# A change to a kernel

A Trainium2 kernel in raw Bass. Each change is traced through the code before it is run; then its result is given, and at the end why.

## The inputs

From the reference program:

~~~python
D_MODEL = 1024
BATCH = 1
SEQ = 256
DEPTH = 2
N_MEM = 256
HEAD_DIM = 64
ROPE_THETA = 500000.0
ROPE_FRACTION = 4
RMS_EPS = 1e-6
NEG_INF = -1e30
TINY = 1e-20
DSA_HEADS = 8
DSA_IDX_HEADS = 8
DSA_IDX_DIM = 32
DSA_TOPK = 256
DSA_QBLOCK = 128
MOBA_HEADS = 8
MOBA_BLOCK = 256
MOBA_TOPK = 3
MOBA_QBLOCK = 32
NSA_HEADS = 16
NSA_GROUPS = 4
NSA_CMP_LEN = 32
NSA_CMP_STRIDE = 16
NSA_SEL_LEN = 64
NSA_SEL_TOPK = 16
NSA_WINDOW = 512
NSA_QBLOCK = 32
NSA_FORCE = 1e4
MEM_HEADS = 4
MEM_HEAD_DIM = 128
D_FF = ((8 * D_MODEL + 3 * 256 - 1) // (3 * 256)) * 256
AB_SIZES = (DSA_HEADS * HEAD_DIM, HEAD_DIM, HEAD_DIM, DSA_IDX_HEADS * DSA_IDX_DIM, DSA_IDX_DIM, DSA_IDX_HEADS, MOBA_HEADS * HEAD_DIM, MOBA_HEADS * HEAD_DIM, MOBA_HEADS * HEAD_DIM)
AB_WIDTH = sum(AB_SIZES)
AB_MIX_WIDTH = (DSA_HEADS + MOBA_HEADS) * HEAD_DIM
C_SIZES = (NSA_HEADS * HEAD_DIM,) + (NSA_GROUPS * HEAD_DIM,) * 6 + (NSA_HEADS * 3,)
C_WIDTH = sum(C_SIZES)
C_MIX_WIDTH = NSA_HEADS * HEAD_DIM
def setup_inputs(seed=0):
    out = dict(first_inputs(seed))
    for name, value in second_inputs(seed + 1).items():
        if name != "x":
            out[name + "_2"] = value
    return out
def setup_inputs(seed=0):
    import zlib
    import numpy as np
    out = dict(_drawn_inputs(seed))
    spreads = {}
    factors = {'norm_mem': 8.0,
     'norm_mem_src': 8.0,
     'dsa_q_norm': 8.0,
     'dsa_k_norm': 8.0,
     'moba_q_norm': 8.0,
     'moba_k_norm': 6.549,
     'nsa_q_norm': 8.0,
     'nsa_kcmp_norm': 8.0,
     'nsa_ksel_norm': 8.0,
     'nsa_kwin_norm': 8.0,
     'nsa_cmp_pos_k': 8.0,
     'mem_q_norm': 8.0,
     'mem_k_norm': 8.0,
     'norm1_g_2': 3.481,
     'pool_scale_2': 8.0,
     'conv_b_2': 14.545,
     'rg_b_r_2': 44.74,
     'rg_b_i_2': 64.0,
     'norm2_g_2': 12.571,
     'router_group_b_2': 28.091,
     'router_expert_b_2': 44.747,
     'norm_f_g_2': 8.164}
    for name, (base, spread) in spreads.items():
        noise = np.random.default_rng([zlib.crc32(name.encode()), seed]).standard_normal(out[name].shape)
        drawn = base * np.exp(spread * noise) if base else spread * noise
        out[name] = jnp.asarray(drawn.astype(out[name].dtype))
    for name, factor in factors.items():
        out[name] = (out[name] * factor).astype(out[name].dtype)
    return out
~~~

## The kernel

This version passes the check below. Parts that the changes do not touch are left out, as marked.

~~~python
from contextlib import ExitStack
import math
import numpy as np
import concourse.bass as bass
from concourse import mybir
F32 = mybir.dt.float32
F32R = mybir.dt.float32r
I32 = mybir.dt.int32
ALU = mybir.AluOpType
ACT = mybir.ActivationFunctionType
AX = mybir.AxisListType.X
P = 128
T = 256
C = T // P
D = 1024
KC = D // P
# ... lines 17 to 24 left out
HEADS_SQUARED = ("a", "bq", "bk", "mk0", "memq0", "memq0b", "keys", "q0", "q1", "mk1", "memq1", "memq1b")
# ... lines 26 to 55 left out
        self.unit, self.units, self.pair, self.last = unit, -(-k // 4), pair, last
        self.end = unit + self.units
        self.done_act, self.done_dve = done_act, done_dve
# ... lines 59 to 61 left out
        self.slabs, self.loads, self.width, self.dmas = [], [], [], []
        self.act = self.dve = 0
        self.turns, self.turn_act, self.turn_dve = 0, [0], [0]
        self.turn_in_scores = set()
        self.items = self.outs = self.emptied = 0
    def product(self, w, width, k=KC, evac="both", first=0, pair=None):
        out = []
        for c0 in range(first, first + width, 512):
            n = min(512, first + width - c0)
            self.act += evac == "both"
            self.dve += 1 if evac == "both" else 2
            pair = (self.slabs[-1].pair + 1 if self.slabs else 0) % 2 if pair is None or out else pair
            last = next((v for v in reversed(self.slabs) if v.pair == pair), None)
            s = Slab(w, c0, n, k, evac, len(self.width), pair, last, self.act, self.dve)
            self.slabs.append(s)
            self.loads.append(s)
            self.width += [min(4, k) * n] * s.units
            self.dmas += [1] * s.units
            out.append(s)
        return out
# ... lines 82 to 105 left out
        batch = self.turns
# ... lines 107 to 109 left out
        run = Run(n, per, self.item(n), self.outs, batch, self.emptied, tiles)
# ... lines 111 to 124 left out
        self.first, self.last = 2, n - 1
class Experts:
    def __init__(self, base):
        self.base, self.end = base, base + 6 * N_RUN
# ... lines 129 to 137 left out
        self.prob, self.masked, self.probt = tiles
        self.n, self.per, self.first, self.outs, self.batch, self.banks = n, per, first, outs, batch, banks
class Branch:
    def __init__(self, q, k, nk, bias, v, out):
        self.q, self.k, self.nk, self.bias, self.v, self.out = q, k, nk, bias, v, out
class Item:
    def __init__(self, branches, scale, weight=None, first=None):
        self.branches, self.scale, self.weight, self.first = branches, scale, weight, first
        self.at = (0, branches[0].nk)
        self.width = branches[0].nk + branches[1].nk
def build(nc, a, out):
    ctx = ExitStack()
    with ctx:
# ... lines 151 to 155 left out
        def flag(name):
            if name not in flags:
                flags[name] = sem(name)
            return flags[name]
# ... lines 160 to 163 left out
        ahi, alo = sb("ahi", [P, KC, T], F32R), sb("alo", [P, KC, T], F32R)
        bhi, blo = sb("bhi", [P, KC, T], F32R), sb("blo", [P, KC, T], F32R)
        z = sb("z", [P, 9216])
        feat = sb("feat", [P, 5120])
# ... lines 168 to 186 left out
        row_scale, half_scale, half_scale2 = (sb(n, [P, C]) for n in ("row_scale", "half_scale", "half_scale2"))
        mem_scale = sb("mem_scale", [P, C])
        q_sum, q_y, q_t, q_u = (sb(n, [P, 2 * C])[:, :] for n in ("q_sum", "q_y", "q_t", "q_u"))
# ... lines 190 to 203 left out
        psum = [ctx.enter_context(nc.psum_tensor(f"bank{i}", [P, 512], F32)) for i in range(8)]
        G, TB, SCB = psum[0:4], psum[4:6], psum[6:8]
# ... lines 206 to 213 left out
        hi_done, lo_done, unit_used = (sem(n) for n in ("hi_done", "lo_done", "unit_used"))
        slab_act, slab_dve = sem("slab_emptied_act"), sem("slab_emptied_dve")
        turned, turn_act, turn_dve = sem("turned"), sem("turn_emptied_act"), sem("turn_emptied_dve")
        scored, item_masked, exped = sem("scored"), sem("item_masked"), sem("exped")
        item_weighed, prob_scaled, pved = sem("item_weighed"), sem("prob_scaled"), sem("pved")
        heads_hi, heads_lo = sem("heads_hi"), sem("heads_lo")
# ... lines 220 to 227 left out
        L = [{}, {}]
# ... lines 229 to 368 left out
        def last_bank(c, n):
            return TB[n] if c else y_bank(N_GRP + 1, n)
        def rows_of(t_, g):
            return t_[:, :, P * (g % 2):P * (g % 2) + P]
        def bank_of(s, c):
# ... lines 374 to 379 stand in the diff
            return SCB[0] if c == 0 else G[2 * (1 - L[1]["vg"][0].pair)]
        def key_blocks(v, half_):
            return v[DH * half_:DH * half_ + DH, 0:P].rearrange("p (b a n) -> p b a n", b=2, a=2)[:, :, half_, :]
        def pair(view, first):
# ... lines 384 to 409 left out
        JOBSM = [pair(ZM, P * i) for i in range(4)]
# ... lines 411 to 421 left out
        def items0():
            out_ = []
            for q0, k0, one_key, bias, v0, dv, chunk in ((2048, 3072, False, causal, BV, DH, 4), (1024, 768, True, dsa_bias, AV, 0, 0)):
                for h in range(8):
                    r = slice(DH * (h % 2), DH * (h % 2) + DH)
                    branches = []
                    for c in range(C):
                        nk = P * (c + 1)
# ... lines 430 to 435 left out
        def items1():
            out_ = []
            for h0 in (0, 2, 8, 10):
                for h, c in [(h0 + i + (4 + (i ^ 1) - i if second else 0), c) for i in range(2) for c in range(C) for second in range(2)]:
                    (jq, half_), g = place1(h), h // 4
                    r = slice(DH * half_, DH * half_ + DH)
                    nk, q = P * (c + 1), 2048 + T * jq + P * c
                    branches = [Branch(feat[r, q:q + P], keys[r, T * (g // 2):T * (g // 2) + nk], nk, causal[:, c, 0:nk],
# ... lines 444 to 449 left out
        def items_mem(l):
            return [Item([Branch(feat[:, T * h + P * c:T * h + P * (c + 1)], memk[l][:, h, :], T, zero[:, :],
                                 [memv[l][:, b, P * h:P * h + P] for b in range(C)],
                                 G[h // 2][:, T * (h % 2) + P * c:T * (h % 2) + P * c + P]) for c in range(C)], P ** -0.5)
                    for h in range(4)]
        mem_q_scale = s_t[:, 48:56].rearrange("p (c h) -> p c h", c=C)
        mem_bias = s_u[:, 48:56].rearrange("p (h c) -> p h c", c=C)
        mem_max = s_y[:, 48:56].rearrange("p (h c) -> p h c", c=C)
# ... lines 458 to 466 left out
        def _(sp):
# ... lines 468 to 495 left out
            def load_slab(s):
                for i in range(s.units):
                    u, nk, part = s.unit + i, min(4, s.k), s.order[i]
# ... lines 499 to 598 left out
        def _(pool):
# ... lines 600 to 614 left out
                                        base=P * c - (CMP_LEN - 1), pattern=[[-CMP_STRIDE, 1]], channel_multiplier=1))
            for t in range(16):
                ins = pool.memset(numbers[:, t:t + 1], 1.0 / (t + 1))
            ins.then_inc(flag("masks_ready"), 1)
# ... lines 619 to 625 stand in the diff
                    step(pool.tensor_tensor(q_t, q_y, q_y, ALU.mult))
                    step(pool.tensor_tensor(q_u, q_t, q_sum, ALU.mult))
                    step(pool.tensor_scalar(q_u, q_u, 1.5, None, ALU.add))
# ... lines 629 to 637 stand in the diff
                    for n in range(2):
                        nk = it.branches[n].nk
                        pn = p_[:, it.at[n]:it.at[n] + nk]
                        inv = item_inv[:, 2 * t + n:2 * t + n + 1]
                        if it.weight is None:
                            ins = pool.tensor_tensor(pn, pn, inv.broadcast_to([P, nk]), ALU.mult)
                        else:
                            ins = pool.tensor_scalar(pn, pn, inv, it.weight[:, n:n + 1], ALU.mult, ALU.mult)
                    ins.then_inc(prob_scaled, 1)
# ... lines 647 to 670 left out
            pool.wait_ge(slab_act, L[0]["in"][1].done_act)
            pool.wait_ge(slab_dve, L[0]["in"][1].done_dve)
# ... lines 673 to 679 left out
            ins.then_inc(flag("qk_ready0"), 1)
            for n, v, first, g in ((1, vq, 20, N_BQ), (2, vk, 36, N_BK)):
                pool.wait_ge(flag("head_scales"), n + 1)
                norm_heads(v, first, [(v, g)]).then_inc(flag("qk_ready0"), 1)
# ... lines 684 to 690 stand in the diff
            pool.memset(KCT, 0.0)
            pool.memset(POST_GROUP, 0.0).then_inc(flag("cmp_cleared"), 1)
            pool.wait_ge(flag("keys_normed"), 1)
            keys_ = ((heads(Z1, KSEL, 4, DH), N_KS), (heads(Z1, KWIN, 4, DH), N_KW))
            for v, g in keys_:
                ins = pool.tensor_tensor(v, v, gains[:, g, :].unsqueeze(1).unsqueeze(1).broadcast_to([P, C, 4, DH]), ALU.mult)
# ... lines 697 to 700 left out
            for n, last in ((0, L[1]["q0turn"] + 2), (1, L[1]["q1turn2"] + 1)):
                pool.wait_ge(flag("q_plain1"), n + 1)
                pool.wait_ge(turned, last)
                rope(heads(Z1, NQ + 512 * n, 8, DH), ROPET1).then_inc(flag("q_roped1"), 1)
# ... lines 705 to 711 stand in the diff
            pool.wait_ge(turn_act, plan.turn_act[N["uturn"] + 6])
            for g, w in enumerate(POOL_WINDOWS):
                p_, src, span = POOLT[:, g, :], UPT[:, g, :], 1
                cur = src
                while span < w:
                    nxt = pool_sum[0] if cur is not pool_sum[0] else pool_sum[1]
# ... lines 718 to 729 left out
            pool.wait_ge(slab_dve, N["out"][0].done_dve)
# ... lines 731 to 777 left out
        def _(act):
            step = Chain(act, act_step)
            at = [0]
# ... lines 781 to 795 left out
            def product(slabs, dst, src=bank_of, scale=True, ahead=2):
                for s in slabs:
                    split_to(s.end + ahead)
                    if s.evac == "both":
                        act.wait_ge(unit_used, s.end)
                        act.activation(dst(s, 0), src(s, 0), ACT.Copy, scale=row_scale[:, 0:1] if scale is True else scale
                                       ).then_inc(slab_act, 1)
            def to_t(base, batches, gain, dst):
                for b in batches:
                    act.wait_ge(turned, base + b + 1)
                    bank = turn_bank(base + b)
                    for n in range(2):
                        k = 2 * b + n
                        ins = act.activation(dst[:, k, :], bank[:, T * n:T * n + T], ACT.Copy,
                                             scale=gain(k) if callable(gain) else gain)
                    ins.then_inc(turn_act, 1)
            def squares(src, tag, scratch=2048, first=0):
                for c in range(C):
                    ins = act.activation(z[:, scratch + D * c:scratch + D * c + D], src[:, c, :], ACT.Square,
                                         accum_out=sumsq[:, first + c:first + c + 1])
# ... lines 816 to 825 left out
            def attention(items, run, banks, apart=False, between=None):
                n, per = run.n, run.per
                def exp_item(i):
                    it, g = items[i], run.first + i
# ... lines 830 to 832 left out
                    for m in range(2):
                        a_, b_ = it.at[m], it.at[m] + it.branches[m].nk
                        ins = act.activation(run.prob[g % 4][:, a_:b_], run.masked[g % 2][:, a_:b_], ACT.Exp, scale=-1.0,
                                             bias=item_min[:, 2 * i + m:2 * i + m + 1],
                                             accum_out=item_sum[:, 2 * i + m:2 * i + m + 1])
                    ins.then_inc(exped, 1)
                for t in range(0, n + 8, 2):
                    if t >= 8 and (t - 6) % per == 0:
                        k = banks[(t - 6) // per - 1]
                        act.wait_ge(pved, run.outs + t - 6)
                        act.activation(head_rows(k, apart)[0], G[k][:, :].rearrange("p (k t) -> p k t", k=2),
                                       ACT.Copy).then_inc(heads_hi, 1)
                    if t < n:
                        exp_item(t)
                    if 0 <= t - 4 < n:
                        i = t - 3
                        act.wait_ge(turned, run.batch + i + 1)
                        if i >= 2:
                            act.wait_ge(pved, run.outs + i - 1)
                        w = items[i].width
                        act.activation(run.probt[1][:, 0:w], TB[(run.batch + i) % 2][:, 0:w], ACT.Copy).then_inc(turn_act, 1)
# ... lines 854 to 856 left out
                        between(t)
            def mem_attention(run, banks):
                for t in range(8):
                    if t < 4:
# ... lines 861 to 867 stand in the diff
                    i = t - 3
                    if 0 <= i < 4 and i % 2:
                        act.wait_ge(turned, run.batch + i + 1)
                        if i >= 2:
                            act.wait_ge(pved, run.outs + i - 1)
                        act.activation(run.probt[1], TB[(run.batch + i) % 2][:, :], ACT.Copy).then_inc(turn_act, 1)
                    if t >= 5 and t % 2:
                        k = banks[(t - 5) // 2]
                        act.wait_ge(pved, run.outs + t - 3)
                        act.activation(ahi[:, 2 * k:2 * k + 2, :], G[k][:, :].rearrange("p (k t) -> p k t", k=2),
                                       ACT.Copy).then_inc(heads_hi, 1)
            def ff_up_out(b, j, static=True):
                for c in range(C):
                    if c == 0:
                        act.wait_ge(unit_used, ff_gu_unit(j))
                        if not static or ff_n(j) >= 1:
                            act.wait_ge(ff_silu, ff_n(j))
                    act.activation(silu[:, c, 0, :], up_bank(b, j, c)[:, 0:FB], ACT.Tanh, scale=half_scale[:, c:c + 1]).then_inc(ff_tanh, 1)
            def ff_hidden(j, dst=FHI):
                act.wait_ge(ff_turned, ff_n(j) + 1)
                act.activation(dst, SCB[0][:, :].rearrange("p (f t) -> p f t", f=2), ACT.Copy).then_inc(ff_hi, 1)
# ... lines 889 to 998 left out
            for l in range(2):
# ... lines 1000 to 1006 left out
                if l == 0:
# ... lines 1008 to 1039 left out
                    def relu(i):
                        g, nk = s["index"] + i, P * (i // 8 + 1)
# ... lines 1042 to 1065 left out
                else:
# ... lines 1067 to 1108 left out
                    def compressed(t):
# ... lines 1110 to 1115 left out
                        if t == 12:
                            v = M[1]["v"]
                            act.wait_ge(unit_used, v.end)
                            act.activation(memv[1][:, 0, :], bank_of(v, 0), ACT.Copy, scale=mem_scale[:, 0:1]).then_inc(slab_act, 1)
# ... lines 1120 to 1122 left out
                act.wait_ge(slab_dve, M[l]["kv"][-1].done_dve)
                act.activation(zv(4944, 512), memk_rows[l], ACT.Square).then_inc(flag("heads_squared"), 1)
# ... lines 1125 to 1130 left out
                act.wait_ge(slab_dve, s["out"][-1].done_dve)
                squares(x, f"memq{l}")
                zm = lambda s_, c: ZM[:, c, s_.c0:s_.c0 + 256]
                product(s["mq"][0:1], zm, scale=1.0)
                for b in range(2):
                    act.wait_ge(turned, M[l]["kturn"] + 2)
                    act.activation(memo[:, 2048 * l + 512 * b:2048 * l + 512 * b + 512],
# ... lines 1138 to 1152 stand in the diff
                to_t(s["fturn"], range(2), gain_of(G_FFN[l]), bhi)
                product(s["mo"][1:2], None)
                to_t(s["fturn"], range(2, 4), gain_of(G_FFN[l]), bhi)
                act.wait_ge(slab_dve, s["mo"][-1].done_dve)
                squares(x, f"ffn{l}")
                split_to(at[0] + 1)
                act.wait_ge(flag("rows_scaled"), ROWS_SCALED.index(f"ffn{l}") + 1)
# ... lines 1160 to 1165 left out
            act.wait_ge(flag("rows_scaled"), ROWS_SCALED.index("mix2") + 1)
            for n in range(5):
                product(N["in"][n:n + 1], lambda s_, c: ZA[:, n, c, :])
                if n == 3:
                    act.wait_ge(flag("minus_abs_lambda"), 1)
                    act.activation(LAM[:, 1, :], LAM[:, 1, :], ACT.Exp).then_inc(flag("exp_lambda"), 1)
# ... lines 1172 to 1175 left out
            for k in range(8):
# ... lines 1177 to 1184 left out
                bank = TB[(N["gturn"] + k) % 2]
# ... lines 1186 to 1225 left out
            for n in range(2):
                for c in range(C):
                    act.wait_ge(slab_dve, N["out"][n].done_dve - 1 + c)
                    part = zv(2048, D)[:, c, 512 * n:512 * n + 512]
# ... lines 1230 to 1241 left out
            for n in range(2):
                for c in range(C):
                    act.wait_ge(scatter_added, 4 * N_GRP + 2 * n + c + 1)
                    part = zv(2048, D)[:, c, 512 * n:512 * n + 512]
# ... lines 1246 to 1248 left out
            act.wait_ge(flag("rows_scaled"), ROWS_SCALED.index("final") + 1)
            for n in range(2):
                half = XN[:, 0, 512 * n:512 * n + 512]
                act.activation(half, half, ACT.Copy, scale=row_scale[:, 0:1]).then_inc(flag("out_ready0"), 1)
        @block.vector
        def _(dve):
            step = Chain(dve, dve_step)
            at = [0]
            def lo(u, slot, n):
                dve.wait_ge(hi_done, u + 1)
                dve.tensor_tensor(wlo[slot][:, 0:n], raw[slot][:, 0:n], whi[slot][:, 0:n].bitcast(F32),
                                  ALU.subtract).then_inc(lo_done, 1)
            def split_to(end):
# ... lines 1262 to 1268 stand in the diff
                    dve.wait_ge(hi_done, u + 1)
                ins = dve.tensor_tensor(wlo[u % RING][:, half], raw[u % RING][:, half], whi[u % RING][:, half].bitcast(F32), ALU.subtract)
# ... lines 1271 to 1276 stand in the diff
                                  ALU.subtract).then_inc(lo_done, 1)
            def product(slabs, dst, src=bank_of, scale=True, ahead=2):
                for s in slabs:
                    split_to(s.end + ahead)
                    dve.wait_ge(unit_used, s.end)
                    if s.evac == "both":
                        if scale is None:
                            dve.tensor_copy(dst(s, 1), src(s, 1)).then_inc(slab_dve, 1)
                        else:
                            dve.tensor_scalar(dst(s, 1), src(s, 1), (row_scale if scale is True else scale)[:, 1:2], None,
                                              ALU.mult).then_inc(slab_dve, 1)
                    else:
                        for c in range(C):
                            if dst is None:
                                xs = x[:, c, s.c0:s.c0 + s.width]
                                dve.tensor_tensor(xs, xs, bank_of(s, c), ALU.add).then_inc(slab_dve, 1)
                            else:
                                dst(s, c)
                if slabs[-1].evac == "dve":
                    dve.wait_ge(slab_dve, slabs[-1].done_dve)
# ... lines 1297 to 1335 left out
            def to_t(base, batches, gain, hi_, dst):
                for b in batches:
                    dve.wait_ge(turn_act, plan.turn_act[base + b + 1])
                    bank = turn_bank(base + b)
# ... lines 1340 to 1345 left out
            def turns(base, n, dst):
                for b in range(n):
                    dve.wait_ge(turned, base + b + 1)
                    dve.tensor_copy(dst(b), turn_bank(base + b)[:, :]).then_inc(turn_dve, 1)
                dve.wait_ge(turn_dve, plan.turn_dve[base + n])
# ... lines 1351 to 1377 left out
            def attention(items, run, banks, apart=False, between=None, ahead=None, late=None):
                n, per = run.n, run.per
                def mask_item(i):
                    it, g = items[i], run.first + i
# ... lines 1382 to 1384 left out
                    for m, b_ in enumerate(it.branches):
                        s_ = slice(it.at[m], it.at[m] + b_.nk)
# ... lines 1387 to 1393 left out
                for t in range(0, n + 10, 2):
                    if t < n:
                        mask_item(t)
                    if t >= 10 and (t - 8) % per == 0:
# ... lines 1398 to 1401 left out
                        dve.tensor_tensor(lo_, G[k][:, :].rearrange("p (k t) -> p k t", k=2), hi_.bitcast(F32),
                                          ALU.subtract).then_inc(heads_lo, 1)
# ... lines 1404 to 1407 left out
                    if 0 <= t - 4 < n:
                        i = t - 4
                        dve.wait_ge(turned, run.batch + i + 1)
                        if i >= 2:
                            dve.wait_ge(pved, run.outs + i - 1)
                        w = items[i].width
                        dve.tensor_copy(run.probt[0][:, 0:w], TB[(run.batch + i) % 2][:, 0:w]).then_inc(turn_dve, 1)
# ... lines 1415 to 1418 left out
                        if 0 <= i < n:
                            weigh_item(i)
                    if between and not apart:
                        between(t)
# ... lines 1423 to 1433 stand in the diff
            def mem_attention(l, run, second_turn, banks):
                def weigh(i):
                    dve.wait_ge(exped, run.first + i + 1)
# ... lines 1437 to 1478 stand in the diff
                    dve.wait_ge(ff_tanh, 2 * n + c + 1)
                    if c == 0 and (not static or n >= 1):
                        dve.wait_ge(ff_turned, n)
                    gate, up, t1 = up_bank(b, j, c)[:, 0:FB], up_bank(b, j, c)[:, FB:2 * FB], silu[:, c, 1, :]
# ... lines 1483 to 1487 left out
            def ff_hidden(b, j, hi_=FHI, dst=FLO):
                dve.wait_ge(ff_hi, b.start + j + 1)
                dve.tensor_tensor(dst, SCB[0][:, :].rearrange("p (f t) -> p f t", f=2), hi_.bitcast(F32),
                                  ALU.subtract).then_inc(ff_lo, 1)
# ... lines 1492 to 1652 left out
            for l in range(2):
                s = L[l]
                row_scales(f"mix{l}")
                if l == 0:
# ... lines 1657 to 1684 left out
                    def logit(i):
                        c, h, g = i // 8, i % 8, s["index"] + i
                        nk = P * (c + 1)
# ... lines 1688 to 1695 left out
                    def best_keys(t):
                        c, part = t // 4, t % 4
                        nk = P * (c + 1)
# ... lines 1699 to 1735 left out
                else:
# ... lines 1737 to 1805 left out
                    def compressed(t):
# ... lines 1807 to 1812 left out
                        if t == 13:
                            v = M[1]["v"]
                            dve.wait_ge(unit_used, v.end)
                            dve.tensor_scalar(memv[1][:, 1, :], bank_of(v, 1), mem_scale[:, 1:2], None, ALU.mult).then_inc(slab_dve, 1)
                        if t == 34:
                            split_to(M[1]["v"].end + 2)
                    def second_turn(t):
# ... lines 1820 to 1832 left out
                to_t(s["mturn"], range(2), gain_of(G_MEM[l]), bhi, blo)
                product(s["out"][1:2], None)
                split_to(s["mq"][0].end + 1)
                to_t(s["mturn"], range(2, 4), gain_of(G_MEM[l]), bhi, blo)
                split_to(s["mq"][0].end + 2)
# ... lines 1838 to 1846 stand in the diff
                product(s["mo"][0:1], None)
                to_t(s["fturn"], range(2), gain_of(G_FFN[l]), bhi, blo)
                product(s["mo"][1:2], None, ahead=1)
                split_to(s["mo"][1].end + 2)
                to_t(s["fturn"], range(2, 4), gain_of(G_FFN[l]), bhi, blo)
# ... lines 1852 to 2084 left out
        def _(pe):
# ... lines 2086 to 2089 left out
            def unit_ready(u):
                pe.wait_ge(lo_done, u + 1)
            def banks_emptied(s):
                if s.last:
                    pe.wait_ge(slab_act, s.last.done_act)
                    pe.wait_ge(slab_dve, s.last.done_dve)
            def half_group(s, n, lhi, llo, upper=None):
# ... lines 2097 to 2099 left out
                if n % 4 == 0:
                    unit_ready(s.unit + i)
                slot = (s.unit + i) % RING
                for k in (2 * h, 2 * h + 1):
                    kk, w = 4 * s.order[i] + k, slice(s.width * k, s.width * k + s.width)
                    rows_hi_, rows_lo_ = upper if upper and kk >= 4 else (lhi, llo)
                    ins = mm3(bank_of(s, c), rows_hi_[:, kk, P * c:P * c + P], rows_lo_[:, kk, P * c:P * c + P],
# ... lines 2107 to 2113 stand in the diff
                    for i in range(s.units):
                        u, nk = s.unit + i, min(4, s.k)
                        unit_ready(u) if u else pe.wait_ge(flag("first_lo"), 1)
                        if left is not None:
                            emptied(left + 2 * i + 1)
                        if ready:
                            ready(i)
                        wh, wl = (w[u % RING][:, 0:nk * s.width].rearrange("p (k n) -> p k n", k=nk) for w in (whi, wlo))
                        for c in range(C):
                            if between:
                                between(group)
                            group += 1
                            for k in range(nk):
                                kk = 4 * s.order[i] + k
                                if u == 0 and (c, k) == (0, 2):
                                    unit_ready(u)
                                if left is not None and (c, k) == (0, 2):
                                    emptied(left + 2 * i + 2)
                                if halfway and k == 2:
                                    halfway(group - 1)
# ... lines 2134 to 2148 stand in the diff
                            w = slice(s.width * k, s.width * k + s.width)
                            ins = mm3(bank_of(s, c), lhi[:, k, P * c:P * c + P], llo[:, k, P * c:P * c + P],
                                      whi[slot][:, w], wlo[slot][:, w], k == 0, k == s.k - 1)
                ins.then_inc(unit_used, 1)
            def turn_free(n):
                if n >= 2:
                    if plan.turn_act[n - 1]:
                        pe.wait_ge(turn_act, plan.turn_act[n - 1])
                    if plan.turn_dve[n - 1]:
                        pe.wait_ge(turn_dve, plan.turn_dve[n - 1])
                return turn_bank(n)
            def emptied(n):
                pe.wait_ge(turn_act, plan.turn_act[n]) if plan.turn_act[n] else None
                pe.wait_ge(turn_dve, plan.turn_dve[n]) if plan.turn_dve[n] else None
            def to_t(base, nk, src):
                for b in range(nk // 2):
                    bank = turn_free(base + b)
# ... lines 2166 to 2168 left out
                    ins.then_inc(turned, 1)
                emptied(base + nk // 2)
            def half_t(base, part, src, sem_, count):
                pe.wait_ge(sem_, count)
                for b in (2 * part, 2 * part + 1):
                    bank = turn_free(base + b)
# ... lines 2175 to 2178 left out
            def turns(base, jobs, drain=True):
                for b in range(len(jobs) // 2):
                    bank = turn_free(base + b)
                    for n in range(2):
                        for c in range(C):
                            ins = pe.transpose(bank[:, T * n + P * c:T * n + P * c + P], jobs[2 * b + n](c), ident[:, :])
                    ins.then_inc(turned, 1)
                if drain:
                    emptied(base + len(jobs) // 2)
            def attention(items, run, between=None, outs_free=None, behind=None):
                n = run.n
                def turn_item(i):
                    pe.wait_ge(prob_scaled, run.outs + i + 1)
                    bank = turn_free(run.batch + i)
# ... lines 2193 to 2195 left out
                for t in range(0, n + 6, 2):
                    if t < n:
                        g = run.first + t
                        pe.wait_ge(item_masked, g) if t else pe.wait_ge(exped, g)
                        for m in range(2):
                            for i in (t, t + 1):
                                it = items[i]
                                b_ = it.branches[m]
# ... lines 2204 to 2210 left out
                    if 0 <= t - 6 < n:
# ... lines 2212 to 2218 left out
                        for m in range(2):
                            blocks_ = len(items[two[0]].branches[m].v)
                            for b in range(blocks_):
                                for i in two:
                                    it = items[i]
                                    b_ = it.branches[m]
                                    a_ = it.at[m] + P * b
                                    ins = pe.matmul(b_.out, b_.v[b], run.probt[i % 2][:, a_:a_ + P], start=b == 0 and not it.first,
                                                    stop=b == blocks_ - 1 and (m == 1 or not it.first))
                                    if m == 1 and b == blocks_ - 1:
                                        ins.then_inc(pved, 1)
                    if 0 <= t - 4 < n:
                        turn_item(t - 3)
# ... lines 2232 to 2250 stand in the diff
                        bank = turn_free(run.batch + i)
                        for b in range(4):
                            ins = pe.transpose(bank[:, P * b:P * b + P], run.prob[i][:, P * b:P * b + P], ident[:, :])
                        ins.then_inc(turned, 1)
                    if 0 <= t - 4 < 4:
                        i = t - 4
                        emptied(run.batch + i + 1)
# ... lines 2258 to 2261 left out
                        ins.then_inc(pved, 1)
# ... lines 2263 to 2354 left out
            for l in range(2):
# ... lines 2356 to 2420 left out
                else:
                    def keys_between(group):
# ... lines 2423 to 2426 left out
                        if group == 9:
                            turns(s["cmpkvturn"], JOBSC, drain=False)
                            bank = turn_free(s["posturn"])
# ... lines 2430 to 2453 left out
                    def vg_between(group):
                        if group == 0:
                            pe.wait_ge(flag("cmp_k_ready"), 1)
                            bank = turn_free(s["kcturn"])
# ... lines 2458 to 2480 left out
                    def compressed(t):
# ... lines 2482 to 2484 left out
                        if t in (2, 4):
# ... lines 2486 to 2488 left out
                            bank = turn_free(s["cmpturn"] + c)
# ... lines 2490 to 2494 left out
                    def out_half(n):
                        if n % 4 == 0:
                            pe.wait_ge(heads_lo, s["heads"].banks + 2 + n // 2)
                        half_group(s["out"][0], n, ahi, alo)
                    def values_out(t):
                        if t == 22:
                            pe.wait_ge(slab_act, M[1]["v"].done_act)
                            pe.wait_ge(slab_dve, M[1]["v"].done_dve)
# ... lines 2503 to 2510 left out
                def mq_between(group):
                    if group == 1:
                        half_t(s["mturn"], 1, xsrc, slab_dve, s["out"][1].done_dve)
                    if group == 3:
                        pe.wait_ge(flag("mem_k_normed"), l + 1)
                        turns(M[l]["kturn"], [lambda c, h=h: memk_rows[l][:, c, P * h:P * h + P] for h in range(4)], drain=False)
                    if group == 6:
# ... lines 2518 to 2524 stand in the diff
                two_banks(s["mo"][0], ahi, alo, lambda: pe.wait_ge(heads_lo, s["mheads"].banks + 2))
                product(s["mo"][1:2], ahi, alo, between=lambda group:
                        half_t(s["fturn"], 0, xsrc, slab_dve, s["mo"][0].done_dve) if group == 1 else None)
                s["ff"].left = s["fturn"]
                emptied(s["fturn"] + 2)
                following = N["hturn"] if l else L[1]["hturn"]
                blocks(s["ff"], lambda: half_t(s["fturn"], 1, xsrc, slab_dve, s["mo"][1].done_dve),
                       lambda: half_t(following, 0, xsrc, flag(f"ff_added{l}"), 1))
            def slab_turns(n):
                s_ = N["in"][n]
                pe.wait_ge(slab_act, s_.done_act)
                pe.wait_ge(slab_dve, s_.done_dve)
                turns(N["uturn"] + 2 * n, [lambda c, k=k: ZA[:, n, c, P * k:P * k + P] for k in range(4)], drain=False)
# ... lines 2538 to 2543 left out
            def gate_matmuls(k):
                pe.wait_ge(flag("convolved"), k + 1)
                bank = turn_free(N["gturn"] + k)
# ... lines 2547 to 2557 left out
            def pooled_between(group):
                if group == 4:
                    pe.wait_ge(flag("pooled"), 1)
                    for b in range(2):
                        bank = turn_free(N["yturn"] + b)
# ... lines 2563 to 2734 left out
~~~

## The check

Each version is built for the chip and then run in the instruction-level simulator with its race detector on. The run must end, and the outputs must be finite and agree with the reference within bounds. A version can fail by a data race, a semaphore race, a deadlock, NaN or inf, wrong values, a read of memory that it has not written, or a refusal by the build. The simulator fills memory that was never written with NaN and refuses most reads of bytes that still belong to an earlier tile.

## Change 1, to the kernel above

~~~diff
--- before.py
+++ after.py
@@ -374,6 +374,8 @@
             return G[2 * s.pair + c][:, 0:s.width]
         def turn_bank(n):
             return (SCB if n in plan.turn_in_scores else TB)[n % 2]
+        def mem_score_bank(run, i):
+            return SCB[(run.first + i) % 2] if i < 2 else G[i]
         def gain_of(g):
             return lambda k: cols[:, 0, 8 * g + k:8 * g + k + 1]
         def cmp_bank(c):
@@ -619,7 +621,6 @@
             def mem_q_scales(l):
                 by_token = lambda v: v.rearrange("p (c h) -> p c h", c=C)
                 pool.wait_ge(flag("heads_squared"), HEADS_SQUARED.index(f"memq{l}b") + 1)
-                step(pool.tensor_tensor(by_token(q_sum), by_token(q_sum), half_scale2[:, :].unsqueeze(2).broadcast_to([P, C, 2]), ALU.mult))
                 step(pool.tensor_scalar(q_sum, q_sum, -0.5 / P, -0.5 * EPS, ALU.mult, ALU.add))
                 step(pool.tensor_scalar(q_y.bitcast(I32), q_sum.bitcast(I32), -0.5, SEED, ALU.mult, ALU.add))
                 for _ in range(3):
@@ -629,9 +630,9 @@
                     step(pool.tensor_tensor(q_y, q_y, q_u, ALU.mult))
                 pool.tensor_tensor(mem_q_scale[:, :, 2:4], by_token(q_y), half_scale[:, :].unsqueeze(2).broadcast_to([P, C, 2]),
                                    ALU.mult).then_inc(flag("mem_q_scaled"), 1)
-            def scale_probs(items, run, first=0):
+            def scale_probs(items, run, only=None):
                 for t, it in enumerate(items):
-                    if t < first:
+                    if only is not None and t != only:
                         continue
                     p_ = run.prob[(run.first + t) % 4]
                     pool.wait_ge(item_weighed, run.outs + t + 1)
@@ -684,7 +685,7 @@
                 pool.wait_ge(flag("qk_ready0"), n + 1)
             scale_probs(items0(), L[0]["heads"])
             mem_q_scales(0)
-            scale_probs(items_mem(0), L[0]["mheads"], 2)
+            scale_probs(items_mem(0), L[0]["mheads"], 1)
             pool.wait_ge(flag("rows_scaled"), ROWS_SCALED.index("mix1") + 1)
             pool.memset(VBLK, 0.0)
             pool.memset(HID, 0.0)
@@ -705,7 +706,7 @@
                 pool.wait_ge(flag("q_roped1"), n + 1)
             scale_probs(items1(), L[1]["heads"])
             mem_q_scales(1)
-            scale_probs(items_mem(1), L[1]["mheads"], 2)
+            scale_probs(items_mem(1), L[1]["mheads"], 1)
             pool.wait_ge(pved, L[1]["mheads"].outs + 4)
             pool.memset(GATEW, 0.0).then_inc(flag("gate_weights_zeroed"), 1)
             pool.wait_ge(turned, N["uturn"] + 10)
@@ -861,7 +862,7 @@
                         g = run.first + t
                         act.wait_ge(item_masked, g + 1)
                         for m in range(2):
-                            ins = act.activation(run.prob[t][:, T * m:T * m + T], SCB[g % 2][:, T * m:T * m + T], ACT.Exp,
+                            ins = act.activation(run.prob[t][:, T * m:T * m + T], mem_score_bank(run, t)[:, T * m:T * m + T], ACT.Exp,
                                                  scale=mem_q_scale[:, m, t:t + 1], bias=mem_bias[:, t, m:m + 1],
                                                  accum_out=item_sum[:, 2 * t + m:2 * t + m + 1])
                         ins.then_inc(exped, 1)
@@ -1138,15 +1139,16 @@
                                    TB[(M[l]["kturn"] + b) % 2][:, :], ACT.Copy).then_inc(turn_act, 1)
                 head_squares([(heads(ZM, 0, 2, P), heads(zv(2048, 512), 0, 2, P))], s["mq"][0:1], f"memq{l}")
                 split_to(s["mo"][0].end)
-                act.wait_ge(unit_used, s["mq"][1].end)
-                for c, rows_ in enumerate((bank_of(s["mq"][1], 0), zm(s["mq"][1], 1))):
+                act.wait_ge(flag("mem_queries_row0"), l + 1)
+                for c in range(C):
                     if c:
-                        act.wait_ge(slab_dve, s["mq"][1].done_dve)
+                        act.activation(zm(s["mq"][1], 0), bank_of(s["mq"][1], 0), ACT.Copy).then_inc(slab_act, 1)
+                        act.wait_ge(unit_used, s["mq"][1].end)
+                    rows_ = bank_of(s["mq"][1], c)
                     for h in range(2):
                         ins = act.activation(zv(2048, 512)[:, c, 256 + P * h:256 + P * h + P], rows_[:, P * h:P * h + P],
-                                             ACT.Square, accum_out=q_sum[:, 2 * c + h:2 * c + h + 1])
+                                             ACT.Square, scale=row_scale[:, c:c + 1], accum_out=q_sum[:, 2 * c + h:2 * c + h + 1])
                 ins.then_inc(flag("heads_squared"), 1)
-                act.activation(zm(s["mq"][1], 0), bank_of(s["mq"][1], 0), ACT.Copy).then_inc(slab_act, 1)
                 mem_attention(s["mheads"], (0, 1))
                 split_to(s["mo"][-1].end)
                 product(s["mo"][0:1], None)
@@ -1262,7 +1264,7 @@
                 while at[0] < min(end, E.base):
                     lo(at[0], at[0] % RING, plan.width[at[0]])
                     at[0] += 1
-            def half_lo(part):
+            def half_lo(part, left_done=None):
                 u = at[0]
                 half = slice(UNIT // 2 * part, UNIT // 2 * part + UNIT // 2)
                 if part == 0:
@@ -1271,6 +1273,8 @@
                 if part:
                     ins.then_inc(lo_done, 1)
                     at[0] += 1
+                elif left_done:
+                    ins.then_inc(left_done, 1)
             def expert_lo(u):
                 dve.wait_ge(hi_done, u + 1)
                 dve.tensor_tensor(wlo[u % RING][:, :], RAW[plan.raw_slot(u)], whi[u % RING][:, :].bitcast(F32),
@@ -1423,11 +1427,12 @@
                         between(t + 1)
                     if late:
                         late(t)
-            def mem_q_norm(l, n):
+            def mem_q_norm(l, n, before_roots):
                 dve.wait_ge(flag("heads_squared"), HEADS_SQUARED.index(f"memq{l}") + 1)
                 ss = s_mean[:, 0:2 * C].rearrange("p (c h) -> p c h", c=C)
                 step(dve.tensor_reduce(ss, heads(zv(2048, 512), 256 * n, 2, P), AX, ALU.add))
                 step(dve.tensor_tensor(ss, ss, half_scale2[:, :].unsqueeze(2).broadcast_to([P, C, 2]), ALU.mult))
+                before_roots()
                 rsqrt(2 * C, P)
                 step(dve.tensor_tensor(mem_q_scale[:, :, 2 * n:2 * n + 2], s_y[:, 0:2 * C].rearrange("p (c h) -> p c h", c=C),
                                        half_scale[:, :].unsqueeze(2).broadcast_to([P, C, 2]), ALU.mult))
@@ -1437,42 +1442,47 @@
                     dve.reciprocal(item_inv[:, 2 * i:2 * i + 2], item_sum[:, 2 * i:2 * i + 2]).then_inc(item_weighed, 1)
                 def scale_item(i):
                     dve.wait_ge(item_weighed, run.outs + i + 1)
+                    if i == 2:
+                        dve.wait_ge(prob_scaled, run.outs + 2)
                     for m in range(2):
                         pm = run.prob[i][:, T * m:T * m + T]
                         ins = dve.tensor_tensor(pm, pm, item_inv[:, 2 * i + m:2 * i + m + 1].broadcast_to([P, T]), ALU.mult)
                     ins.then_inc(prob_scaled, 1)
-                for t in range(8):
-                    if t < 4:
-                        g = run.first + t
-                        dve.wait_ge(scored, g + 1)
-                        step(dve.tensor_reduce(mem_max[:, t, :], SCB[g % 2][:, :].rearrange("p (c n) -> p c n", c=C), AX, ALU.max))
-                        if t == 2:
-                            weigh(1)
-                            scale_item(1)
-                            dve.wait_ge(flag("mem_q_scaled"), l + 1)
-                        dve.scalar_tensor_tensor(out=mem_bias[:, t, :], in0=mem_max[:, t, :], scalar=-1.0, in1=mem_q_scale[:, :, t],
-                                                 op0=ALU.mult, op1=ALU.mult).then_inc(item_masked, 1)
-                    if t == 0:
-                        dve.wait_ge(turned, second_turn + 1)
-                        dve.tensor_copy(feat[:, 512:1024], turn_bank(second_turn)[:, :]).then_inc(turn_dve, 1)
-                    if t == 1:
-                        weigh(0)
-                        scale_item(0)
-                    if 3 <= t < 5:
-                        weigh(t - 1)
-                    i = t - 3
-                    if 0 <= i < 4 and i % 2 == 0:
-                        dve.wait_ge(turned, run.batch + i + 1)
-                        if i >= 2:
-                            dve.wait_ge(pved, run.outs + i - 1)
-                        dve.tensor_copy(run.probt[0], TB[(run.batch + i) % 2][:, :]).then_inc(turn_dve, 1)
-                    if t in (4, 5):
-                        half_lo(t - 4)
-                    if t >= 5 and t % 2:
-                        k = banks[(t - 5) // 2]
-                        dve.wait_ge(heads_hi, run.banks + (t - 5) // 2 + 1)
-                        dve.tensor_tensor(alo[:, 2 * k:2 * k + 2, :], G[k][:, :].rearrange("p (k t) -> p k t", k=2),
-                                          ahi[:, 2 * k:2 * k + 2, :].bitcast(F32), ALU.subtract).then_inc(heads_lo, 1)
+                def peak(t):
+                    dve.wait_ge(scored, run.first + t + 1)
+                    step(dve.tensor_reduce(mem_max[:, t, :], mem_score_bank(run, t)[:, :].rearrange("p (c n) -> p c n", c=C), AX, ALU.max))
+                    if t == 2:
+                        dve.wait_ge(flag("mem_q_scaled"), l + 1)
+                    dve.scalar_tensor_tensor(out=mem_bias[:, t, :], in0=mem_max[:, t, :], scalar=-1.0, in1=mem_q_scale[:, :, t],
+                                             op0=ALU.mult, op1=ALU.mult).then_inc(item_masked, 1)
+                def turned_prob(i):
+                    dve.wait_ge(turned, run.batch + i + 1)
+                    if i >= 2:
+                        dve.wait_ge(pved, run.outs + i - 1)
+                    dve.tensor_copy(run.probt[0], TB[(run.batch + i) % 2][:, :]).then_inc(turn_dve, 1)
+                def heads_out(n):
+                    k = banks[n]
+                    dve.wait_ge(heads_hi, run.banks + n + 1)
+                    dve.tensor_tensor(alo[:, 2 * k:2 * k + 2, :], G[k][:, :].rearrange("p (k t) -> p k t", k=2),
+                                      ahi[:, 2 * k:2 * k + 2, :].bitcast(F32), ALU.subtract).then_inc(heads_lo, 1)
+                peak(0)
+                peak(1)
+                dve.wait_ge(turned, second_turn + 1)
+                dve.tensor_copy(feat[:, 512:1024], turn_bank(second_turn)[:, :]).then_inc(turn_dve, 1)
+                weigh(0)
+                scale_item(0)
+                weigh(1)
+                peak(2)
+                peak(3)
+                turned_prob(0)
+                for i in (2, 3):
+                    weigh(i)
+                    scale_item(i)
+                turned_prob(2)
+                half_lo(0, flag("mem_out_left_lo"))
+                heads_out(0)
+                half_lo(1)
+                heads_out(1)
             def ff_silu_(b, j, static=True):
                 n = b.start + j
                 for c in range(C):
@@ -1838,9 +1848,11 @@
                 row_scales(f"memq{l}")
                 zm = lambda s_, c: ZM[:, c, s_.c0:s_.c0 + 256]
                 product(s["mq"][0:1], zm, scale=None)
-                mem_q_norm(l, 0)
-                dve.wait_ge(turned, s["mqturn"] + 1)
-                dve.tensor_copy(feat[:, 0:512], turn_bank(s["mqturn"])[:, :]).then_inc(turn_dve, 1)
+                def first_queries():
+                    dve.wait_ge(turned, s["mqturn"] + 1)
+                    dve.tensor_copy(feat[:, 0:512], turn_bank(s["mqturn"])[:, :]).then_inc(turn_dve, 1)
+                mem_q_norm(l, 0, first_queries)
+                dve.wait_ge(flag("heads_squared"), HEADS_SQUARED.index(f"memq{l}b") + 1)
                 product(s["mq"][1:2], zm, scale=None, ahead=0)
                 mem_attention(l, s["mheads"], s["mqturn"] + 1, (0, 1))
                 split_to(s["mo"][-1].end)
@@ -2107,7 +2119,7 @@
                               whi[slot][:, w], wlo[slot][:, w], 4 * i + k == 0, 4 * i + k == s.k - 1)
                 if n % 4 == 3:
                     ins.then_inc(unit_used, 1)
-            def product(slabs, lhi, llo, between=None, left=None, ready=None, halfway=None, upper=None):
+            def product(slabs, lhi, llo, between=None, left=None, ready=None, halfway=None, upper=None, first_rows=None):
                 group = 0
                 for s in slabs:
                     banks_emptied(s)
@@ -2134,15 +2146,18 @@
                                 rows_hi_, rows_lo_ = upper if upper and kk >= 4 else (lhi, llo)
                                 ins = mm3(bank_of(s, c), rows_hi_[:, kk, P * c:P * c + P], rows_lo_[:, kk, P * c:P * c + P],
                                           wh[:, k, :], wl[:, k, :], i + k == 0, 4 * i + k == s.k - 1)
+                            if first_rows and c == 0 and s is slabs[-1] and i == s.units - 1:
+                                ins.then_inc(first_rows, 1)
                         ins.then_inc(unit_used, 1)
             def two_banks(s, lhi, llo, second):
                 before = s.last
                 pe.wait_ge(slab_act, before.done_act)
                 pe.wait_ge(slab_dve, before.done_dve)
-                unit_ready(s.unit)
+                pe.wait_ge(flag("mem_out_left_lo"), 1 + (s is not L[0]["mo"][0]))
                 slot = s.unit % RING
                 for h in range(2):
                     if h:
+                        unit_ready(s.unit)
                         second()
                     for c in range(C):
                         for k in (2 * h, 2 * h + 1):
@@ -2232,19 +2247,21 @@
                     if behind:
                         behind(t)
             def mem_attention(items, run, s_):
-                for t in range(8):
-                    if t < 4:
-                        it, g = items[t], run.first + t
-                        if t % 2 == 0:
-                            emptied(s_["mqturn"] + 1 + t // 2)
-                        pe.wait_ge(exped, g - 1)
-                        for m, b_ in enumerate(it.branches):
-                            ins = pe.matmul(SCB[g % 2][:, it.at[m]:it.at[m] + b_.nk], b_.q, b_.k, start=True, stop=True)
-                        ins.then_inc(scored, 1)
-                    if t == 1:
-                        pe.wait_ge(slab_act, s_["mq"][1].done_act)
-                        pe.wait_ge(slab_dve, s_["mq"][1].done_dve)
-                        turns(s_["mqturn"] + 1, JOBSM[2:4], drain=False)
+                def score_item(i):
+                    it, bank = items[i], mem_score_bank(run, i)
+                    for m, b_ in enumerate(it.branches):
+                        ins = pe.matmul(bank[:, it.at[m]:it.at[m] + b_.nk], b_.q, b_.k, start=True, stop=True)
+                    ins.then_inc(scored, 1)
+                emptied(s_["mqturn"] + 1)
+                pe.wait_ge(exped, run.first)
+                for i in (0, 1):
+                    score_item(i)
+                pe.wait_ge(slab_act, s_["mq"][1].done_act)
+                pe.wait_ge(slab_dve, s_["mq"][1].done_dve)
+                turns(s_["mqturn"] + 1, JOBSM[2:4])
+                for i in (2, 3):
+                    score_item(i)
+                for t in range(3, 8):
                     if 0 <= t - 3 < 4:
                         i = t - 3
                         pe.wait_ge(prob_scaled, run.outs + i + 1)
@@ -2518,7 +2535,7 @@
                         pe.wait_ge(slab_act, s["mq"][0].done_act)
                         pe.wait_ge(slab_dve, s["mq"][0].done_dve)
                         turns(s["mqturn"], JOBSM[0:2], drain=False)
-                product(s["mq"], bhi, blo, left=s["mturn"], between=mq_between)
+                product(s["mq"], bhi, blo, left=s["mturn"], between=mq_between, first_rows=flag("mem_queries_row0"))
                 emptied(M[l]["kturn"] + 2)
                 mem_attention(items_mem(l), s["mheads"], s)
                 pe.wait_ge(heads_lo, s["mheads"].banks + 1)
~~~

### Trace

1. Hunks in order.
 - `mem_score_bank`: items 0, 1 use SCB, items 2, 3 use G[2], G[3].
 - Pool `mem_q_scales`: the multiply of q_sum by half_scale2 goes.
 - `scale_probs(..., only)`: Pool scales mem item 1 only.
 - ACT exp reads the new bank.
 - ACT squares of mq[1]: wait on `mem_queries_row0`, read PSUM for both rows, `scale=row_scale`, with the row 0 copy between them.
 - DVE `half_lo(part, left_done)`: new semaphore.
 - `mem_q_norm` gets a callback before `rsqrt`.
 - DVE `mem_attention` is unrolled.
 - DVE waits for memq{l}b before copying mq[1].
 - PE `product(first_rows)`, `two_banks` on `mem_out_left_lo`, PE `mem_attention` reordered, and the call with `first_rows`.

2. Score banks. Could score 2 or 3 overwrite live query rows? PE waits `slab_act` and `slab_dve` for mq[1] before `turns(s_["mqturn"] + 1, ...)`, and waited for mq[0] at group 6. ACT's row 0 squares precede its copy, which gives slab_act. ACT's row 1 squares give heads_squared, which DVE awaits before the copy that gives slab_dve. G[2] and G[3] are free. PV outputs use G[h // 2], that is G[0] and G[1]. Mo[0] starts after PE waited prob_scaled outs+4, which follows exp 3, which follows peak 3. No overlap.

3. SCB. PE waits `exped >= run.first`, so all earlier exps are done before items 0 and 1. Pool's index (first+t)%4 had to name ACT's `run.prob[t]` for t = 2 and 3 in the passing code, so first%4 is 0 and item 1 is prob[1]. DVE's reduction of item t precedes item_masked t, and ACT's exp follows it. DVE on t+1 is in another bank. Closed.

4. `first_rows`. Mq has k=8, two units per slab, groups 0..3 for mq[0] and 4..7 for mq[1]. Group 6 is unit 1, c=0. Its last matmul is k=3 with 4*1+3=7, the stop, and increments `mem_queries_row0` once per layer; ACT waits l+1. Group 7 writes the c=1 bank while ACT reads the c=0 bank. ACT then waits unit_used before row 1. No bank collision.

5. Is row_scale written before ACT reads it? DVE runs `row_scales(f"memq{l}")` and then the product of mq[0]. PE waits slab_dve for mq[0] at group 6, before the matmul that signals ACT. The path closes, with no direct rows_scaled wait needed.

6. Scratch. DVE's reduction reads columns 0..255 of each row of zv(2048,512); ACT writes 256..511. Pool reads q_sum after heads_squared b. Disjoint or ordered.

7. DVE `first_queries` waits turned mqturn+1. PE issues that turn at group 6, which needs both mq[1] units split. DVE did `split_to(s["mq"][0].end + 2)` earlier, and that covers them. ACT emptied kturn before its head squares. Then DVE waits for memq b: ACT needs unit_used for mq[1], which PE reaches unaided. No cycle.

8. Attention by hand.
 - DVE peaks 0 and 1, then copies turn mqturn+1 to feat 512:1024; PE's drain waits for this copy and issues scores 2 and 3.
 - DVE weighs and scales 0 (prob_scaled outs+1), weighs 1; Pool scales 1 (outs+2) after item_weighed outs+2.
 - DVE peaks 2 (after mem_q_scaled) and 3, waits turned batch+1, then weighs and scales 2 after prob_scaled outs+2, then 3.
 - PE at t=3 turns item 0, t=4 turns 1 and does PV 0, t=5 turns 2, t=6 turns 3.
 - ACT copies item 1 at t=4 and item 3 at t=6; heads_hi follows pved outs+2 and outs+4.
 - DVE's last ones are turned_prob(2), half, heads_out(0), half, heads_out(1).
 Every wait has an earlier supplier.

9. Could prob_scaled outs+1 be met by Pool's increment? Pool's follows weigh(1), which stands behind scale_item(0) in the strict FIFO VectorE queue. DVE's item 2 waits outs+2 explicitly. The counts are ordered.

10. `mem_out_left_lo`. UNIT//2 is the left half, which holds k=0 and 1 at width 512. PE waits 1 in layer 0, 2 in layer 1, uses only k=0, 1 for h=0, and awaits `unit_ready` at h=1. `half_lo(0)` follows hi_done, so whi is ready too. DVE writes the right half while PE reads the left: disjoint.

11. Values. The removed Pool line multiplied the raw sum of squares by half_scale2. In its place stands `ACT.Square, scale=row_scale[:, c:c + 1]`. The Trainium skill's ScalarE page gives func(scale*in+bias), so the new sum is row_scale² · Σx². Is that equal to half_scale2 · Σx²? The defining lines are left out. The printed uses: `ACT.Tanh, scale=half_scale[:, c:c + 1]` for silu makes half_scale half of row_scale, and the name half_scale2 reads as its square. The norm then normalises half_scale·x and multiplies by half_scale, self-consistent at factor 1/4 in the sum: half_scale · rsqrt(half_scale² · mean) is 1/rms(x).

12. After the change Pool still ends with `mem_q_scale[:, :, 2:4] = q_y * half_scale`. The sum is 4 times the former one, q_y is halved, and the scale for heads 2 and 3 is half of what it was. DVE's `mem_q_norm` for heads 0 and 1 still multiplies by half_scale2, so the two head pairs no longer agree on their formula. The bias uses the same mem_q_scale, so the exponent stays at or below 0: finite, but softmax logits are halved. With mem_q_norm and mem_k_norm gains scaled by 8, the logits are large and the output moves visibly. Had half_scale2 been row_scale², the result would be unchanged; the name and the pairing with half_scale speak against it.

13. Weighing. Synchronisation, banks and turn order close everywhere traced. The fault that remains is numeric and independent of schedule: row_scale where half_scale would reproduce the removed factor. It rests on a definition not printed, so some chance of a pass remains. Forecast: finite wrong values through memory heads 2 and 3.

Verdict before the run: it gives wrong values (chance of passing: 36 in 100).

### Result

The version passed the check. It also gave the right result on a Trainium2 chip.

## Why change 1 passed

A near version failed with a data race:

~~~text
PsumBankConflict: PSUM bank conflict (core 0): DVE READ(bank1) and the earlier Activation READ(bank1) both use PSUM bank 1, partitions 0-31, and nothing orders them: the earlier instruction is Activation instruction #165 and engine DVE is only synchronized with Activation instructions through #159.
Prior Instruction I-1540 : ACT Activation out=[dt.float32@t_z_set+2944:[[9216, 128], [1, 128]], dt.float32@t_q_sum_set+3:[[4, 128], [1, 1]]] in=[dt.float32@bank1_set+128:[[512, 128], [1, 128]], 0, dt.float32@t_row_scale_set+1:[[2, 128], [1, 1]], 0] func=ActivationFunctionType.Square  update:S[heads_squared]++1
[cut]
~~~

From that version to this one:

~~~diff
--- before.py
+++ after.py
@@ -1853,4 +1853,5 @@
                     dve.tensor_copy(feat[:, 0:512], turn_bank(s["mqturn"])[:, :]).then_inc(turn_dve, 1)
                 mem_q_norm(l, 0, first_queries)
+                dve.wait_ge(flag("heads_squared"), HEADS_SQUARED.index(f"memq{l}b") + 1)
                 product(s["mq"][1:2], zm, scale=None, ahead=0)
                 mem_attention(l, s["mheads"], s["mqturn"] + 1, (0, 1))
~~~

The most exposed place is the row 1 bank of `mq[1]`. ACT formerly squared row 1 from the SBUF copy `zm(s["mq"][1], 1)`, after `act.wait_ge(slab_dve, s["mq"][1].done_dve)`, so DVE had already finished with the bank. Now both engines read `bank_of(s["mq"][1], 1)`: ACT for its squares, DVE for `product(s["mq"][1:2], zm, scale=None, ahead=0)`. Both would otherwise wait only for `unit_used`, which orders each behind PE but not one behind the other.

The added `dve.wait_ge(flag("heads_squared"), ...)` orders them. ACT increments that semaphore on its last row 1 square, so the DVE copy starts afterwards.

The near version lacks this line. Its message names ACT's read of `bank1` at +128, with output `q_sum` at +3. That is c = 1, h = 1, the instruction carrying `S[heads_squared]++1`. The DVE instruction is not named; it is likely the row 1 copy. The deciding rule comes from the message and the Trainium skill's PSUM page: two engines may not access one bank and quadrant at once, two reads included. The page says such reads mostly return wrong data on the chip. The near version's chip behaviour is not run.

On values, the pass shows that squaring with `row_scale` fits the check. The definition of `half_scale2` is not printed.

The trace in hindsight. The forecast was wrong. Steps 11 and 12 went wrong. They took `half_scale2` to be the square of `half_scale`, from its name and from the Tanh use, and then built a fourfold sum and halved logits on that reading. The result contradicts it: `scale=row_scale[:, c:c + 1]` inside Square replaces the removed multiply within the bounds.

A printed clue pointed the other way. Pool computes `-0.5 / P, -0.5 * EPS` on the sum. An unscaled EPS suits a sum of squares of row-scaled queries, so a factor of row_scale²; a quarter of that would call for a quarter of EPS. Step 12's statement that the two head pairs no longer agree on their formula falls with the same assumption, and so does step 13's claim that a numeric fault remains. The clue is strong but no proof, since the definition is left out.

Step 2 did state the decisive order: row 1 squares give `heads_squared`, which DVE awaits before its copy. It used this for the reuse of score banks and never named the ACT against DVE read conflict that the wait prevents. The other counts hold.

To carry over. When a change moves an engine's read from an SBUF copy back to the PSUM bank, check that every other engine reading that bank is ordered against it, reads included. When a factor is folded into an activation's scale, test the guess about its value against the epsilon beside it, not against a tensor's name.
